# A change to a kernel

A Trainium2 kernel in raw Bass. Each change is traced through the code before it is run; then its result is given, and at the end why.

## The inputs

From the reference program:

~~~python
D_MODEL = 1024
BATCH = 1
SEQ = 512
DEPTH = 1
HEAD_DIM = 64
A_HEADS = D_MODEL // (2 * HEAD_DIM)
A_KV_HEADS = max(1, A_HEADS // 4)
A_WINDOW = 128
B_HEADS = D_MODEL // (2 * HEAD_DIM)
B_PATTERNS = ((128, 1), (512, 4), (2048, 16))
BLOCK = 128
ROPE_THETA = 10000.0
EPS = 1e-6
NEG = -1e30
A_WIDTH = A_HEADS * HEAD_DIM
A_KV_WIDTH = A_KV_HEADS * HEAD_DIM
B_WIDTH = B_HEADS * HEAD_DIM
MIX_WIDTH = A_WIDTH + B_WIDTH
IN_SPLITS = (A_WIDTH, A_KV_WIDTH, A_KV_WIDTH, A_WIDTH, B_WIDTH, B_WIDTH, B_WIDTH, B_WIDTH)
IN_WIDTH = sum(IN_SPLITS)
DEPTH_2 = 2
GRID_W = 64
CTX_LEN = 256
D_CONV = 512
CONV_K = 31
D_SSD = 512
SSD_HEADDIM = 64
SSD_HEADS = D_SSD // SSD_HEADDIM
SSD_GROUPS = 2
SSD_STATE = 128
SSD_CONV_K = 5
SSD_CHUNK = 128
D_BC = SSD_GROUPS * SSD_STATE
D_XBC = D_SSD + 2 * D_BC
D_MIX = D_CONV + D_SSD
D_IN = 2 * D_CONV + D_SSD + D_XBC + 2 * SSD_HEADS
MOE_GROUPS = 4
MOE_PER_GROUP = 4
N_EXPERTS = MOE_GROUPS * MOE_PER_GROUP
MOE_TOPK = 2
EXPERT_FF = 256
def setup_inputs(seed=0):
    out = dict(first_inputs(seed))
    for name, value in second_inputs(seed + 1).items():
        if name != "x":
            out[name + "_2"] = value
    return out
def setup_inputs(seed=0):
    import zlib
    import numpy as np
    out = dict(_drawn_inputs(seed))
    spreads = {}
    factors = {'q_norm_a': 5.551,
     'k_norm_a': 6.275,
     'sinks_a': 8.0,
     'q_norm_b': 5.507,
     'k_norm_b': 5.838,
     'ctx_2': 3.477,
     'c_ctx_2': 3.358,
     'g_mix_2': 5.319,
     'g_ffn_2': 4.681,
     'conv_b_2': 5.504,
     'conv_ln_g_2': 8.0,
     'conv_ln_b_2': 8.0,
     'ssd_conv_b_2': 5.42,
     'd_skip_2': 200.0,
     'ssd_norm_g_2': 7.756,
     'b_router_group_2': 8.0,
     'b_router_expert_2': 8.0,
     'g_final_2': 22.812}
    for name, (base, spread) in spreads.items():
        noise = np.random.default_rng([zlib.crc32(name.encode()), seed]).standard_normal(out[name].shape)
        drawn = base * np.exp(spread * noise) if base else spread * noise
        out[name] = jnp.asarray(drawn.astype(out[name].dtype))
    for name, factor in factors.items():
        out[name] = (out[name] * factor).astype(out[name].dtype)
    return out
~~~

## The kernel

This version passes the check below. Parts that the changes do not touch are left out, as marked.

~~~python
import concourse.bass as bass
from concourse import mybir
from contextlib import ExitStack
F32 = mybir.dt.float32
ALU = mybir.AluOpType
ACT = mybir.ActivationFunctionType
AX = mybir.AxisListType
P = 128
D = 1024
KC = D // P
SEQ, CTX = 512, 256
NXT, NCT = SEQ // P, CTX // P
NT = NXT + NCT
TOK = SEQ + CTX
EPS, LN_EPS = 1e-6, 1e-5
HD = 64
# ... lines 17 to 23 left out
CK, SK = 31, 5
DC = DS = 512
SH = 8
# ... lines 27 to 31 left out
C_ID, C_LE, C_LT, C_GE, C_GT, C_ONE = (P * n for n in range(6))
# ... lines 33 to 39 left out
V_L = 24
V_LN = 40
B_QK, B_SK, B_DTB, B_AL, B_DS, B_BR, B_GF = 0, 256, 264, 296, 328, 344, 384
NB = B_GF + D
NEVER = -1 << 30
class Mark:
    def __init__(self, sem, count, loop):
        self.sem, self.count, self.loop = sem, count, loop
    def value(self):
        if self.loop is None:
            return self.count
        return self.loop.value(self.sem, self.count)
class Loop:
# ... lines 53 to 70 left out
    def ahead(self, lane, less):
        return Mark(lane.sem, -less, self)
# ... lines 73 to 76 left out
        self.loop, self.sem, self.count = loop, sem, count
# ... lines 78 to 83 left out
class Lane:
    def __init__(self, book, eng, sem, by=1):
        self.book, self.eng, self.sem, self.by, self.count = book, eng, sem, by, 0
# ... lines 87 to 89 left out
    def mark(self, inst):
        inst.then_inc(self.sem, self.by)
        loop = self.book.loop
        if loop is None:
            self.count += self.by
            return Mark(self.sem, self.count, None)
        k = self.sem.name
        loop.local[k] = loop.local.get(k, 0) + self.by
        return Mark(self.sem, loop.local[k], loop)
    def last(self):
        loop = self.book.loop
        if loop is None:
            return Mark(self.sem, self.count, None)
        return Mark(self.sem, loop.local.get(self.sem.name, 0), loop)
    def need(self, *marks):
        best = {}
        todo = list(marks)
        while todo:
            m = todo.pop(0)
            if m is None:
                continue
            if isinstance(m, (list, tuple)):
                todo = list(m) + todo
                continue
            k = (m.sem.name, id(m.loop) if m.loop is not None and m.loop.i is not None else None)
            size = m.count if k[1] else m.value()
            if k not in best or best[k][0] < size:
                best[k] = (size, m)
        for (name, in_loop), (size, m) in best.items():
            if in_loop:
                if self.seen.get((name, in_loop), NEVER) >= size:
                    continue
                self.seen[name, in_loop] = size
            else:
                if self.seen.get(name, 0) >= size or size <= 0:
                    continue
                if self.book.loop is None:
                    self.seen[name] = size
            self.eng.wait_ge(m.sem, m.value())
def stage(nc, name):
    pass
def program(nc, ins, out, known):
    book = Book(known)
    ctx = ExitStack()
    with ctx:
        def sem(name):
            return ctx.enter_context(nc.semaphore(name))
        pe = Lane(book, nc.tensor, sem("pe_done"))
        dve = Lane(book, nc.vector, sem("dve_done"))
        act = Lane(book, nc.scalar, sem("act_done"))
        pool = Lane(book, nc.gpsimd, sem("pool_done"))
        sp = nc.sync
        PE, DVE, ACTE, POOL = nc.tensor, nc.vector, nc.scalar, nc.gpsimd
        lanes = [pe, dve, act, pool]
        spl = Lane(book, nc.sync, sem("sync_done"))
# ... lines 145 to 162 left out
        def phase(name=""):
            stage(nc, name)
            marks = [x.last() for x in lanes]
            for x in lanes:
                x.need(*marks)
        sb = ctx.enter_context(nc.sbuf_tensor("arena", [P, 53200], F32))
        top = [0]
        def place(n):
            at = top[0]
            top[0] += n
            return at
        def view(at, *dims):
            n = 1
            for d in dims:
                n *= d
            v = sb[:, at:at + n]
            if len(dims) == 2:
                v = v.rearrange("p (a b) -> p a b", b=dims[1])
            elif len(dims) == 3:
                v = v.rearrange("p (a b c) -> p a b c", b=dims[1], c=dims[2])
            return v
        NSLOT = 4
        SLOT = KC * 512
        ring_at = place(NSLOT * SLOT)
        resid = view(place(NT * D), NT, D)
        const = view(place(NCONST), NCONST)
        vec = view(place(5 * P), 5 * P)
        bc = view(place(NB), NB)
        mods = view(place(LAYERS * 48 * 2), LAYERS, 48, 2)
        router = view(place(LAYERS * KC * 20), LAYERS, KC, 20)
        gate_at = place(2 * D)
        gates = view(gate_at, 2, D)
        stat_at = place(1024)
        zone = top[0]
        ident = const[:, C_ID:C_ID + P]
        ones = const[:, C_ONE:C_ONE + P]
# ... lines 199 to 205 stand in the diff
            return n
# ... lines 207 to 215 stand in the diff
            dst = slot_view(n, width)
            return dst, slot_full[n].mark(sp.dma_start(dst, src.rearrange("(k p) n -> p k n", p=P))), n
        tok_dram = [nc.dram_tensor(f"tokens{l}", (SEQ if l == LAYERS - 1 else TOK, D), F32, kind="Internal").ap() for l in range(LAYERS)]
        out_dram = [nc.dram_tensor(f"expert_out{l}", (NE * BLOCKS[l] * P, D), F32, kind="Internal").ap() for l in range(LAYERS)]
        tok_stored = Lane(book, None, sem("tokens_stored"), 16)
# ... lines 221 to 226 left out
        def load(dst, src):
            nc.scalar.dma_start(dst, src).then_inc(s_small, 16)
# ... lines 229 to 236 left out
        for l in range(LAYERS):
            at = V_L + l * V_LN
# ... lines 239 to 245 left out
        def load_bc(at, src):
            n = src.shape[-1]
            load(bc[:, at:at + n], src.partition_broadcast(P))
        for n, name in enumerate(("q_norm_a", "k_norm_a", "q_norm_b", "k_norm_b")):
            load_bc(B_QK + n * HD, ins[name][0])
        load_bc(B_SK, ins["sinks_a"][0])
        for l in range(LAYERS):
            load_bc(B_DTB + l * 16, ins["dt_bias_2"][l].rearrange("a h -> (a h)"))
            load_bc(B_AL + l * 16, ins["a_log_2"][l].rearrange("a h -> (a h)"))
            load_bc(B_DS + l * 8, ins["d_skip_2"][l])
            load_bc(B_BR + l * 20, ins["b_router_group_2"][l])
# ... lines 257 to 263 stand in the diff
            x.need(m_small)
        nrow = [V_L + 2 * V_LN, 96, 4 * CK, 4 * CK, 80]
        b = bank()
        for g in range(4):
            m = pe.mark(PE.transpose(psum[b][:, g * P:g * P + nrow[g]], rows[0:nrow[g], g, :], ident[0:nrow[g], 0:nrow[g]]))
        b2 = bank()
        m2 = pe.mark(PE.transpose(psum[b2][:, 0:nrow[4]], rows[0:nrow[4], 4, :], ident[0:nrow[4], 0:nrow[4]]))
        dve.need(m)
        for g in range(4):
            mv = dve.mark(DVE.tensor_copy(vec[:, g * P:g * P + nrow[g]], psum[b][:, g * P:g * P + nrow[g]]))
        dve.need(m2)
        mv = dve.mark(DVE.tensor_copy(vec[:, 4 * P:4 * P + nrow[4]], psum[b2][:, 0:nrow[4]]))
        bank_free[b] = bank_free[b2] = mv
        cvec = view(stat_at, KC, 2)
        act.need(mv)
# ... lines 279 to 303 stand in the diff
                act.need(act.last())
                act.mark(ACTE.activation(scratch, src(t), ACT.Square, accum_out=stats[:, at + t:at + t + 1]))
            a, z = at + tiles[0], at + tiles[-1] + 1
            dve.need(act.last())
            m = dve.mark(DVE.tensor_scalar(stats[:, a:z], stats[:, a:z], 1.0 / width, eps, ALU.mult, ALU.add))
# ... lines 309 to 343 left out
        def tok_product(xT, t, w, width, cols=0, start=True, stop=True, kc=KC, b=None, off=0):
            if b is None:
                b = bank()
            for k in range(kc):
                i = PE.matmul(psum[b][:, off:off + width], xT[:, k, t * P:(t + 1) * P], w[:, k, cols:cols + width],
                              start=k == 0, stop=k == kc - 1)
            return b, pe.mark(i)
        z = zone
        hT = view(z, KC, SEQ); z += KC * SEQ
# ... lines 353 to 388 left out
        def rotary(b, m, kind, heads, t, dst, dup):
            n = heads * HD
            slot = unit[0] % 3
# ... lines 392 to 419 left out
            m3 = dve.mark(DVE.tensor_tensor(r3, q3, cosg[:, kind, t:t + 1, :].to_broadcast([P, heads, HD]), ALU.mult))
            dve.need(m2, m3)
            if dup:
                m3 = dve.mark(DVE.tensor_tensor(r3, r3, c3, ALU.add))
# ... lines 424 to 428 left out
            else:
                m3 = dve.mark(DVE.tensor_tensor(r3, r3, c3, ALU.add))
            reads["crs"] = m3
            turns.append((rot, slot, m3, heads, t, dst, dup))
        def turn_heads():
            rot, slot, m3, heads, t, dst, dup = turns.pop(0)
# ... lines 435 to 450 left out
        def in_piece(c0, width, use):
            w, ready, s = fetch(ins["w_in"][0][:, c0:c0 + width], width)
# ... lines 453 to 491 left out
        on = view(tmp_at, 4, HD)
# ... lines 493 to 597 left out
        def transposed(src, tiles, k_of, dst, dst_k, scale=None):
# ... lines 599 to 616 left out
        transposed(mix, list(range(NXT)), KC, mT, 0)
        phase()
        for h in range(2):
            w, ready, s = fetch(ins["w_out"][0][:, h * 512:(h + 1) * 512], 512)
            pe.need(ready)
            for t in range(NXT):
                b, m = tok_product(mT, t, w, 512)
                dve.need(m)
                r = resid[:, t, h * 512:(h + 1) * 512]
# ... lines 626 to 632 stand in the diff
            streams = [(xt, 0), (ct, 1)]
            full = [(xt, 0)] if last else streams
            vl = V_L + l * V_LN
            V_GM, V_GF, V_CB, V_LG, V_LB, V_SB, V_SN = vl, vl + 8, vl + 16, vl + 20, vl + 24, vl + 28, vl + 36
            effs = view(stat_at + 256, 2, KC, 2)
# ... lines 638 to 643 left out
            def gate_rows(g0):
                for _, which in full:
                    for h in range(2):
                        b = bank()
                        for k in range(4):
                            col = mods[:, l, g0 + 4 * h + k, which:which + 1].to_broadcast([P, P])
                            i = PE.matmul(psum[b][:, k * P:(k + 1) * P], col, ident, start=True, stop=True)
                        m = pe.mark(i)
                        act.need(m)
                        bank_free[b] = act.mark(ACTE.activation(gates[:, which, h * 512:(h + 1) * 512], psum[b][:], ACT.Copy))
            z = zone
            hT = view(z, KC, TOK); h_at = z; z += KC * TOK
            sg_at = z; sg = view(z, 4, TOK); z += 4 * TOK
# ... lines 657 to 668 stand in the diff
            xbcx = view(xp_at, KC, SEQ + SK - 1)
            xbcc = view(xp_at + KC * (SEQ + SK - 1), KC, CTX + SK - 1)
            mz = pool.mark(POOL.memset(view(vc_at, 3672), 0.0))
            mz = pool.mark(POOL.memset(view(xp_at, KC * (TOK + 2 * (SK - 1))), 0.0))
            H2 = CK // 2
            H5 = SK // 2
            def feature_piece(c0, which_streams, use, nf=4):
                w, ready, s = fetch(ins["w_in_2"][l][:, c0:c0 + 128 * nf], 128 * nf)
                pe.need(ready)
                for f in range(nf):
                    for ts, which in which_streams:
                        b = bank()
                        n = len(ts) * P
                        for k in range(KC):
                            i = PE.matmul(psum[b][:, 0:n], w[:, k, f * P:(f + 1) * P], hT[:, k, ts[0] * P:ts[0] * P + n],
                                          start=k == 0, stop=k == KC - 1)
                        m = pe.mark(i)
                        use(b, m, f, ts, which, n)
                slot_free[s] = m
            def use_sig(b, m, f, ts, which, n):
                act.need(m)
                bank_free[b] = act.mark(ACTE.activation(sg[:, f, ts[0] * P:ts[0] * P + n], psum[b][:, 0:n], ACT.Sigmoid))
            def use_u(b, m, f, ts, which, n):
                dve.need(m, mz, act.last())
                s3 = sg[:, f, ts[0] * P:ts[0] * P + n]
                p3 = psum[b][:, 0:n]
                if which == 1:
                    o = v3[:, f, H2:H2 + CTX]
                elif f < 2:
                    o = v1[:, f, :, H2:H2 + GRID_W]
                    s3 = s3.rearrange("p (r c) -> p r c", c=GRID_W)
                    p3 = p3.rearrange("p (r c) -> p r c", c=GRID_W)
# ... lines 701 to 728 stand in the diff
            dta = view(stat_at + 416, NT, 16)
            e1 = view(stat_at + 512, NT, 16)
            av = view(stat_at + 608, 16)
            b = bank()
            for t in range(NT):
                for k in range(KC):
                    i = PE.matmul(psum[b][:, 16 * t:16 * t + 16], hT[:, k, t * P:(t + 1) * P], w[:, k, :],
                                  start=k == 0, stop=k == KC - 1)
            m = pe.mark(i)
            slot_free[s] = m
            dve.need(m)
            m = dve.mark(DVE.tensor_tensor(dt, psum[b][:, 0:16 * NT].rearrange("p (t n) -> p t n", n=16),
                                           bc[:, B_DTB + 16 * l:B_DTB + 16 * l + 16].unsqueeze(1).to_broadcast([P, NT, 16]), ALU.add))
            bank_free[b] = m
            act.need(m)
            m = act.mark(ACTE.activation(e1, dt, ACT.Abs))
            act.need(m)
            m = act.mark(ACTE.activation(e1, e1, ACT.Exp, scale=-1.0))
            act.need(m)
            m = act.mark(ACTE.activation(e1, e1, ACT.Ln, bias=1.0))
            ma = act.mark(ACTE.activation(av, bc[:, B_AL + 16 * l:B_AL + 16 * l + 16], ACT.Exp))
            dve.need(m)
# ... lines 751 to 773 stand in the diff
                for j in range(1, CK):
                    dve.need(m)
                    m = dve.mark(DVE.scalar_tensor_tensor(o, v1[:, c, :, j:j + GRID_W], wide(j, c), o, ALU.mult, ALU.add))
            for c in range(2):
                o = cy[:, 2 + c, 0:SEQ]
                m = dve.mark(DVE.tensor_scalar(o, v2[:, c, :], wide(H2, 2 + c), vec[:, V_CB + 2 + c:V_CB + 3 + c], ALU.mult, ALU.add))
                for d in range(1 - ROWS, ROWS):
                    if d == 0:
                        continue
# ... lines 783 to 786 left out
            if not last:
                for c in range(4):
                    o = cy[:, c, SEQ:TOK]
                    m = dve.mark(DVE.tensor_scalar(o, v3[:, c, 0:CTX], wide(0, c), vec[:, V_CB + c:V_CB + c + 1], ALU.mult, ALU.add))
# ... lines 791 to 797 stand in the diff
            for ts, which in full:
                a, n = ts[0] * P, len(ts) * P
                b = bank()
                for c in range(4):
                    i = PE.matmul(psum[b][:, 0:n], ones, cy[:, c, a:a + n], start=c == 0, stop=c == 3)
                m = pe.mark(i)
                act.need(m, dve.last())
                m = act.mark(ACTE.activation(mu[:, 0:n], psum[b][:, 0:n], ACT.Copy, scale=1.0 / DC))
                bank_free[b] = m
# ... lines 807 to 818 left out
                bank_free[b] = m
# ... lines 820 to 823 left out
                dve.need(m)
                m = dve.mark(DVE.tensor_tensor(cy[:, :, a:a + n], cy[:, :, a:a + n],
                                               rs[:, 0:n].unsqueeze(1).to_broadcast([P, 4, n]), ALU.mult))
                act.need(m)
# ... lines 828 to 865 stand in the diff
                              dta[:, :, 8 * d:8 * d + 8], start=True, stop=True)
            i = PE.matmul(psum[b][:, 192:288].rearrange("p (t h) -> p t h", h=16), ones, dta, start=True, stop=True)
            m = pe.mark(i)
            act.need(m)
            act.mark(ACTE.activation(ex, psum[b][:, 0:192].rearrange("p (k t h) -> p k t h", t=NT, h=8), ACT.Exp))
            m = act.mark(ACTE.activation(tot, psum[b][:, 192:288].rearrange("p (t h) -> p t h", h=16), ACT.Exp))
            bank_free[b] = m
# ... lines 873 to 965 stand in the diff
            dve.need(m)
            m = dve.mark(DVE.tensor_tensor(ys[:, 0:len(mt), :], ys[:, 0:len(mt), :],
                                           stats[:, 0:len(mt)].unsqueeze(2).to_broadcast([P, len(mt), DS]), ALU.mult))
            phase()
            syT = view(xp_at, 4, TOK)
            for ts, _ in full:
                transposed(ys, ts, 4, syT, 0, lambda k: vec[:, V_SN + k:V_SN + k + 1])
            phase()
            prod = view(h_at, 4, 512)
            uses = [None] * 4
            for h in range(2):
                w, ready, s = fetch(ins["w_out_2"][l][:, h * 512:(h + 1) * 512], 512)
                pe.need(ready)
                for ts, which in full:
                    for t in ts:
                        b = bank()
                        for k in range(KC):
                            src = cy[:, k, t * P:(t + 1) * P] if k < 4 else syT[:, k - 4, t * P:(t + 1) * P]
# ... lines 984 to 994 left out
            NB_ = BLOCKS[l]
# ... lines 996 to 1030 left out
            for t in mt:
                which = 0 if t < NXT else 1
# ... lines 1033 to 1071 left out
            def first_max(src, n):
                mx, oh, free = tile(n_t, 1), tile(n_t, n), tile(n_t, 1)
# ... lines 1074 to 1090 left out
            for g in range(NG):
                dst = el if g == 0 else pr
# ... lines 1093 to 1189 left out
            def pair_of_experts(lp, i, more):
                def old(key):
# ... lines 1192 to 1212 left out
                def turn(n):
                    u, k = blocks[n]
                    g, s = u * NB_ + k, n % 2
                    bs = bk(gathered[g], n=2)
# ... lines 1217 to 1264 left out
                def store(n):
                    s = n % 2
                    act.need(*use[f"y{s}"])
                    dst = out_dram[l].rearrange("(b p) d -> b p d", p=P)[slc(2 * NB_ * i + n), :, :].rearrange("b p d -> (b p) d")
# ... lines 1269 to 1312 left out
            for n, t in enumerate(mt):
                which = 0 if t < NXT else 1
# ... lines 1315 to 1335 left out
            kept = [(x, x.sem, x.count, x.seen) for x in (pe, dve, act, pool, spl)]
            spl.need(*slot_free)
            with nc.If(busiest > CAP):
                for x, nm in zip((pe, dve, act, pool, spl), ("pe", "dve", "act", "pool", "sync")):
                    x.sem, x.count, x.seen = sem(f"overflow{l}_{nm}_done"), 0, {}
                    book.sems[x.sem.name] = x.sem
                o_full = [Lane(book, None, sem(f"overflow{l}_{nm}_full"), 16) for nm in ("gu", "down")]
# ... lines 1343 to 1393 left out
                for t in mt:
                    which = 0 if t < NXT else 1
                    m = dve.mark(DVE.tensor_tensor(acc[:, t, :], acc[:, t, :], gates[:, which, :], ALU.mult))
                    dve.need(m)
                    m = dve.mark(DVE.tensor_tensor(resid[:, t, :], resid[:, t, :], acc[:, t, :], ALU.add))
                phase("overflow end")
                spl.need(pe.last())
            for n in range(8):
                bank_free[n] = None
# ... lines 1403 to 1412 stand in the diff
            sp.dma_start(out[0, t * P:(t + 1) * P, :], yo[:, t, :]).then_inc(s_out, 16)
        sp.wait_ge(s_out, 16 * NXT)
    return book.found
_NAMES = ["x", "norm_gain", "w_in", "q_norm_a", "k_norm_a", "sinks_a", "q_norm_b", "k_norm_b", "w_out", "c_2", "ctx_2",
          "c_ctx_2", "w_ada_2", "b_ada_2", "g_mix_2", "g_ffn_2", "w_in_2", "conv_w_2", "conv_b_2", "conv_ln_g_2",
          "conv_ln_b_2", "ssd_conv_w_2", "ssd_conv_b_2", "dt_bias_2", "a_log_2", "d_skip_2", "ssd_norm_g_2",
          "w_out_2", "w_router_group_2", "b_router_group_2", "w_router_expert_2", "b_router_expert_2", "w_gate_2",
          "w_up_2", "w_down_2", "g_final_2"]
# ... lines 1421 to 1444 left out
def kernel(**inputs):
# ... lines 1446 to 1451 left out
    for _ in range(2):
        nc = bacc.Bacc("TRN2", target_bir_lowering=False, num_devices=1)
        ins = {n: nc.dram_tensor("in_" + n, a.shape, mybir.dt.from_np(a.dtype), kind="ExternalInput").ap()
# ... lines 1455 to 1459 left out
~~~

## The check

Each version is built for the chip and then run in the instruction-level simulator with its race detector on. The run must end, and the outputs must be finite and agree with the reference within bounds. A version can fail by a data race, a semaphore race, a deadlock, NaN or inf, wrong values, a read of memory that it has not written, or a refusal by the build. The simulator fills memory that was never written with NaN and refuses most reads of bytes that still belong to an earlier tile.

## Change 1, to the kernel above

~~~diff
--- before.py
+++ after.py
@@ -199,7 +199,10 @@
         psum = [ctx.enter_context(nc.psum_tensor(f"psum{n}", [P, 512], F32)) for n in range(8)]
         bank_free = [None] * 8
         turn = [0]
+        banks_held = set()
         def bank():
+            while turn[0] % 8 in banks_held:
+                turn[0] += 1
             n = turn[0] % 8
             turn[0] += 1
             pe.need(bank_free[n])
@@ -207,9 +210,12 @@
         slot_full = [Lane(book, None, sem(f"slot_full{n}"), 16) for n in range(NSLOT)]
         slot_free = [None] * NSLOT
         slot_turn = [0]
+        held = set()
         def slot_view(n, width):
             return sb[:, ring_at + n * SLOT:ring_at + n * SLOT + KC * width].rearrange("p (k n) -> p k n", n=width)
         def fetch(src, width):
+            while slot_turn[0] % NSLOT in held:
+                slot_turn[0] += 1
             n = slot_turn[0] % NSLOT
             slot_turn[0] += 1
             spl.need(slot_free[n])
@@ -257,7 +263,6 @@
             load_bc(B_BR + l * 20 + 4, ins["b_router_expert_2"][l])
             load(router[:, l, :, 0:4], ins["w_router_group_2"][l].rearrange("(k p) n -> p k n", p=P))
             load(router[:, l, :, 4:20], ins["w_router_expert_2"][l].rearrange("(k p) n -> p k n", p=P))
-        load_bc(B_GF, ins["g_final_2"])
         load(resid[:, NXT:NT, :], ins["ctx_2"][0].rearrange("(t p) d -> p t d", p=P))
         m_small = Mark(s_small, small[0], None)
         for x in lanes:
@@ -279,25 +284,42 @@
         for j, at in enumerate((V_C, V_CC)):
             m_cvec = act.mark(ACTE.activation(cvec[:, :, j], vec[:, at:at + KC], ACT.Silu))
         phase()
-        def ada_piece(l, n):
-            w, ready, s = fetch(ins["w_ada_2"][l][:, n * 512:(n + 1) * 512], 512)
-            pe.need(ready)
+        arow = [bc[:, B_GF + n * 512:B_GF + (n + 1) * 512] for n in range(2)]
+        arow_free = [None] * 2
+        ada_late = []
+        def ada_turn():
+            l, n, s, m = ada_late.pop(0)
             b = bank()
+            pe.need(m)
             for f in range(4):
-                for k in range(KC):
-                    i = PE.matmul(psum[b][:, 2 * f:2 * f + 2], w[:, k, f * P:(f + 1) * P], cvec[:, k, :],
-                                  start=k == 0, stop=k == KC - 1)
-            m = pe.mark(i)
-            slot_free[s] = m
-            dve.need(m)
+                i = PE.transpose(psum[b][:, 2 * f:2 * f + 2], arow[s][0:2, f * P:(f + 1) * P], ident[0:2, 0:2])
+            arow_free[s] = pe.mark(i)
+            dve.need(arow_free[s])
             bias = vec[:, P + l * 48 + 4 * n:P + l * 48 + 4 * n + 4].unsqueeze(2).to_broadcast([P, 4, 2])
             bank_free[b] = dve.mark(DVE.tensor_tensor(
                 mods[:, l, 4 * n:4 * n + 4, :], psum[b][:, 0:8].rearrange("p (f j) -> p f j", j=2), bias, ALU.add))
+        def ada_piece(l, n):
+            w, ready, slot = fetch(ins["w_ada_2"][l][:, n * 512:(n + 1) * 512], 512)
+            pe.need(ready)
+            b = bank()
+            for k in range(KC):
+                i = PE.matmul(psum[b][0:2, :], cvec[:, k, :], w[:, k, :], start=k == 0, stop=k == KC - 1)
+            m = pe.mark(i)
+            slot_free[slot] = m
+            s = n % 2
+            act.need(m, arow_free[s])
+            m = act.mark(ACTE.activation(arow[s][0:2, :], psum[b][0:2, :], ACT.Copy))
+            bank_free[b] = m
+            if ada_late:
+                ada_turn()
+            ada_late.append((l, n, s, m))
         ada_todo = [(l, n) for l in range(LAYERS) for n in range(12)]
         def some_ada(n):
             for _ in range(n):
                 if ada_todo:
                     ada_piece(*ada_todo.pop(0))
+                    if not ada_todo or ada_todo[0][1] == 0:
+                        ada_turn()
         stats = view(stat_at + 16, 96)
         def rms_rows(tiles, width, src, scratch, at=0, eps=EPS):
             for t in tiles:
@@ -626,7 +648,6 @@
                 bank_free[b] = dve.mark(DVE.tensor_tensor(r, r, psum[b][:], ALU.add))
             slot_free[s] = m
         phase()
-        some_ada(12)
         for l in range(LAYERS):
             last = l == LAYERS - 1
             xt, ct = list(range(NXT)), list(range(NXT, NT))
@@ -657,12 +678,12 @@
             vc_at = z; z += 3672
             zs_at = z; zs = view(z, NT, DS); z += NT * DS
             xp_at = z; z += KC * (TOK + 2 * (SK - 1))
+            t5_at = z; z += TOK
             assert z <= 53200, z
             xn = view(sg_at, NT, D)
             normed_features(streams, hT, xn,
                             lambda k, w: effs[:, 0, k, w:w + 1], lambda k, w: mods[:, l, k, w:w + 1])
-            phase()
-            gate_rows(16)
+            phase("inproj")
             v1 = view(vc_at, 2, ROWS, GRID_W + CK - 1)
             v2 = view(vc_at + 2 * ROWS * (GRID_W + CK - 1), 2, SEQ)
             v3 = view(vc_at + 2 * ROWS * (GRID_W + CK - 1) + 2 * SEQ, 4, CTX + CK - 1)
@@ -701,28 +722,13 @@
                 else:
                     o = v2[:, f - 2, :]
                 bank_free[b] = dve.mark(DVE.tensor_tensor(o, p3, s3, ALU.mult))
+                u_done.append(bank_free[b])
             def use_xbc(c):
                 def f_(b, m, f, ts, which, n):
                     act.need(m, mz)
                     dst = (xbcx, xbcc)[which][:, c + f, H5:H5 + n]
-                    bank_free[b] = act.mark(ACTE.activation(dst, psum[b][:, 0:n], ACT.Copy))
+                    bank_free[b] = xbc_in[c + f, which] = act.mark(ACTE.activation(dst, psum[b][:, 0:n], ACT.Copy))
                 return f_
-            feature_piece(512, full, use_sig)
-            feature_piece(0, full, use_u)
-            w, ready, s = fetch(ins["w_in_2"][l][:, 1024:1536], 512)
-            pe.need(ready)
-            for ts, which in full:
-                for t in ts:
-                    b, m = tok_product(hT, t, w, 512)
-                    act.need(m)
-                    bank_free[b] = act.mark(ACTE.activation(zs[:, t, :], psum[b][:], ACT.Silu))
-            slot_free[s] = m
-            feature_piece(1536, streams, use_xbc(0))
-            if last:
-                feature_piece(2048, streams, use_xbc(4), nf=2)
-                feature_piece(2304, full, use_xbc(6), nf=2)
-            else:
-                feature_piece(2048, streams, use_xbc(4))
             w, ready, s = fetch(ins["w_in_2"][l][:, 2560:2576], 16)
             pe.need(ready)
             dt = view(stat_at + 320, NT, 16)
@@ -751,23 +757,29 @@
             m = dve.mark(DVE.scalar_tensor_tensor(dt, dt, 0.0, e1, ALU.max, ALU.add))
             dve.need(m, ma)
             m = dve.mark(DVE.scalar_tensor_tensor(dta, dt, -1.0, av.unsqueeze(1).to_broadcast([P, NT, 16]), ALU.mult, ALU.mult))
-            phase()
-            xbc = view(h_at, KC, TOK)
-            def taps5(src, c, n, o):
-                cw = lambda j: vec[:, 4 * P + 40 * l + 8 * j + c:4 * P + 40 * l + 8 * j + c + 1]
-                m = dve.mark(DVE.tensor_scalar(o, src[:, c, 0:n], cw(0), vec[:, V_SB + c:V_SB + c + 1], ALU.mult, ALU.add))
-                for j in range(1, SK):
-                    dve.need(m)
-                    m = dve.mark(DVE.scalar_tensor_tensor(o, src[:, c, j:j + n], cw(j), o, ALU.mult, ALU.add))
-                act.need(m)
-                return act.mark(ACTE.activation(o, o, ACT.Silu))
-            for c in range(KC):
-                taps5(xbcx, c, SEQ, xbc[:, c, 0:SEQ])
-                if c < 6 or not last:
-                    taps5(xbcc, c, CTX, xbc[:, c, SEQ:TOK])
+            xbc_in, u_done = {}, []
+            feature_piece(512, full, use_sig)
+            feature_piece(0, full, use_u)
+            m_u = u_done[-1]
+            w, ready, s = fetch(ins["w_in_2"][l][:, 1024:1536], 512)
+            pe.need(ready)
+            for ts, which in full:
+                for t in ts:
+                    b, m = tok_product(hT, t, w, 512)
+                    act.need(m)
+                    bank_free[b] = act.mark(ACTE.activation(zs[:, t, :], psum[b][:], ACT.Silu))
+            slot_free[s] = m
+            feature_piece(1536, streams, use_xbc(0))
+            if last:
+                feature_piece(2048, streams, use_xbc(4), nf=2)
+                feature_piece(2304, full, use_xbc(6), nf=2)
+            else:
+                feature_piece(2048, streams, use_xbc(4))
+            m_in = pe.last()
             cy = view(sg_at, 4, TOK)
             def wide(j, c):
                 return vec[:, (2 + l) * P + 4 * j + c:(2 + l) * P + 4 * j + c + 1]
+            dve.need(m_u, act.last())
             for c in range(2):
                 o = cy[:, c, 0:SEQ].rearrange("p (r w) -> p r w", w=GRID_W)
                 m = dve.mark(DVE.tensor_scalar(o, v1[:, c, :, 0:GRID_W], wide(0, c), vec[:, V_CB + c:V_CB + c + 1], ALU.mult, ALU.add))
@@ -791,7 +803,40 @@
                     for j in range(1, CK):
                         dve.need(m)
                         m = dve.mark(DVE.scalar_tensor_tensor(o, v3[:, c, j:j + CTX], wide(j, c), o, ALU.mult, ALU.add))
-            phase()
+            m_cy = m
+            t5 = (view(t5_at, SEQ), view(t5_at + SEQ, CTX))
+            t5_free = [None, None]
+            m_xbc = {}
+            for c in [0, 1, 2, 3, 4, 5, 6, 7]:
+                for which in range(2):
+                    if which and last and c >= 6:
+                        continue
+                    src, n = (xbcx, xbcc)[which], (SEQ, CTX)[which]
+                    cw = lambda j: vec[:, 4 * P + 40 * l + 8 * j + c:4 * P + 40 * l + 8 * j + c + 1]
+                    o = t5[which]
+                    dve.need(xbc_in[c, which], t5_free[which])
+                    m = dve.mark(DVE.tensor_scalar(o, src[:, c, 0:n], cw(0), vec[:, V_SB + c:V_SB + c + 1], ALU.mult, ALU.add))
+                    for j in range(1, SK):
+                        dve.need(m)
+                        m = dve.mark(DVE.scalar_tensor_tensor(o, src[:, c, j:j + n], cw(j), o, ALU.mult, ALU.add))
+                    act.need(m)
+                    t5_free[which] = m_xbc[c, which] = act.mark(ACTE.activation(src[:, c, 0:n], o, ACT.Silu))
+            def xb(c, t):
+                src, a = (xbcx, t * P) if t < NXT else (xbcc, (t - NXT) * P)
+                return src[:, c, a:a + P]
+            tk = view(h_at, NT, 6 * P)
+            pe.need(pe.last())
+            act.need(pe.last())
+            for c0, n in ((0, 4), (4, 2)):
+                for t in range(NT):
+                    b = bank()
+                    for j in range(n):
+                        pe.need(m_xbc[c0 + j, 0 if t < NXT else 1])
+                        i = PE.transpose(psum[b][:, j * P:(j + 1) * P], xb(c0 + j, t), ident)
+                    m = pe.mark(i)
+                    act.need(m, m_in)
+                    bank_free[b] = m_tk = act.mark(ACTE.activation(tk[:, t, c0 * P:(c0 + n) * P], psum[b][:, 0:n * P], ACT.Copy))
+            phase("layernorm")
             sqv = view(vc_at, 4, 512)
             mu = view(vc_at + 2048, 512)
             rs = view(vc_at + 2560, 512)
@@ -828,38 +873,34 @@
                 for c in range(4):
                     m = act.mark(ACTE.activation(cy[:, c, a:a + n], cy[:, c, a:a + n], ACT.Silu,
                                                  scale=vec[:, V_LG + c:V_LG + c + 1], bias=vec[:, V_LB + c:V_LB + c + 1]))
-            tk = view(xp_at, NT, 6 * P)
-            for t in range(NT):
-                for c0, n in ((0, 4), (4, 2)):
-                    b = bank()
-                    for j in range(n):
-                        i = PE.transpose(psum[b][:, j * P:(j + 1) * P], xbc[:, c0 + j, t * P:(t + 1) * P], ident)
-                    m = pe.mark(i)
-                    x = (dve, act)[t % 2]
-                    x.need(m)
-                    o, q = tk[:, t, c0 * P:(c0 + n) * P], psum[b][:, 0:n * P]
-                    bank_free[b] = x.mark(DVE.tensor_copy(o, q) if t % 2 == 0 else ACTE.activation(o, q, ACT.Copy))
-            phase()
-            za = h_at
+            phase("ssd")
+            def borrow():
+                n = slot_turn[0] % NSLOT
+                slot_turn[0] += 1
+                for x in (pool, act, dve):
+                    x.need(slot_free[n])
+                held.add(n)
+                return n
+            sets = [borrow(), borrow()]
+            def part(j, at, *dims):
+                return view(ring_at + sets[j] * SLOT + at, *dims)
+            rowf = [part(j, 0, SH, P) for j in range(2)]
+            rowb = [part(j, SH * P, SH, P) for j in range(2)]
+            em = [part(j, 2 * SH * P, SH, P) for j in range(2)]
+            xd = [part(j, 3 * SH * P, 2, DS) for j in range(2)]
+            za = h_at + NT * 6 * P
             ex = view(za, 4, NT, SH); za += 4 * NT * SH
             tot = view(za, NT, 16); za += NT * 16
-            grow = view(za, SH, P); za += SH * P
-            xw = view(za, DS); za += DS
-            hst = view(za, DS); za += DS
-            yt = view(za, DS); za += DS
-            assert za <= h_at + 4 * TOK
-            za = xp_at + NT * 6 * P
-            md = view(za, SH, P); za += SH * P
-            assert za <= 53200
-            ef = view(vc_at + 3072 - 3072, 8)
-            za = xp_at + NT * 6 * P + SH * P
-            ys_at = vc_at
-            ys = view(ys_at, NT, DS)
-            E_at = za
-            ef = view(za, SH, P); za += SH * P
-            assert za <= 53200 + 0, za
-            eb = grow
-            dt_dir = lambda t, d: dt[:, t, 8 * d:8 * d + 8]
+            sm = view(za, 2, 2, P); za += 4 * P
+            yt0 = view(za, DS); za += DS
+            assert za <= h_at + KC * TOK
+            yts = [yt0, view(t5_at, DS)]
+            hs_ = [[view(xp_at + (2 * d + j) * DS, DS) for j in range(2)] for d in range(2)]
+            assert 4 * DS <= 4 * (SEQ + SK - 1)
+            xws = [view(xp_at + KC * (SEQ + SK - 1) + d * DS, DS) for d in range(2)]
+            ys = view(vc_at, NT, DS)
+            mt = [q for ts, _ in full for q in ts]
+            h3 = lambda x: x.rearrange("p (h n) -> p h n", n=HD)
             b = bank()
             for n, (msk, d) in enumerate(((C_LE, 0), (C_GE, 1), (C_GT, 0), (C_LT, 1))):
                 i = PE.matmul(psum[b][:, 48 * n:48 * n + 48].rearrange("p (t h) -> p t h", h=8), const[:, msk:msk + P],
@@ -873,93 +914,121 @@
             dve.need(m)
             for d in range(2):
                 m_ex = dve.mark(DVE.tensor_tensor(ex[:, 2 + d, :, :], ex[:, 2 + d, :, :], dt[:, :, 8 * d:8 * d + 8], ALU.mult))
+            m_h = [dve.mark(DVE.memset(hs_[d][0], 0.0)) for d in range(2)]
+            y_at = {}
             def cst(c):
                 return const[:, c:c + P]
             def per_head(x, n):
                 return x.unsqueeze(2).to_broadcast([P, SH, n])
-            for ts, which in full:
-                for t in ts:
-                    cols = slice(t * P, (t + 1) * P)
-                    bs = bank()
-                    for g in range(2):
-                        i = PE.matmul(psum[bs][:, g * P:(g + 1) * P], xbc[:, 4 + g, cols], xbc[:, 6 + g, cols], start=True, stop=True)
-                    m_s = pe.mark(i)
-                    for d in range(2):
-                        row, colm, keep = ((C_GT, C_LE, C_LE), (C_LT, C_GE, C_GE))[d]
-                        pool.need(pe.last(), dve.last())
-                        mg = pool.mark(POOL.tensor_tensor(grow, cst(row).unsqueeze(1).to_broadcast([P, SH, P]),
-                                                          per_head(dta[:, t, 8 * d:8 * d + 8], P), ALU.mult))
-                        mm = pool.mark(POOL.tensor_tensor(md, cst(keep).unsqueeze(1).to_broadcast([P, SH, P]),
-                                                          per_head(dt_dir(t, d), P), ALU.mult))
-                        pe.need(mg)
-                        e = (ef, eb)[d]
-                        for q in range(2):
-                            b = bank()
-                            for h in range(4):
-                                i = PE.matmul(psum[b][:, h * P:(h + 1) * P], grow[:, 4 * q + h, :], cst(colm), start=True, stop=True)
-                            m = pe.mark(i)
-                            act.need(m, dve.last())
-                            if d and q == 0:
-                                hold = (b, m)
-                                continue
-                            if d:
-                                bb, _ = hold
-                                bank_free[bb] = act.mark(ACTE.activation(e[:, 0:4, :], psum[bb][:].rearrange("p (h l) -> p h l", l=P), ACT.Exp))
-                            bank_free[b] = act.mark(ACTE.activation(e[:, 4 * q:4 * q + 4, :], psum[b][:].rearrange("p (h l) -> p h l", l=P), ACT.Exp))
-                        dve.need(act.last(), mm)
-                        m = dve.mark(DVE.tensor_tensor(e, e, md, ALU.mult))
-                    dve.need(m)
-                    m = dve.mark(DVE.tensor_tensor(ef, ef, eb, ALU.add))
-                    dve.need(m, m_s)
-                    for g in range(2):
-                        m = dve.mark(DVE.tensor_tensor(ef[:, 4 * g:4 * g + 4, :], ef[:, 4 * g:4 * g + 4, :],
-                                                       psum[bs][:, g * P:(g + 1) * P].unsqueeze(1).to_broadcast([P, 4, P]), ALU.mult))
-                    bank_free[bs] = m
-                    pool.mark(POOL.tensor_tensor(ys[:, t, :].rearrange("p (h n) -> p h n", n=HD), tk[:, t, 0:DS].rearrange("p (h n) -> p h n", n=HD),
-                                                 per_head(bc[:, B_DS + 8 * l:B_DS + 8 * l + 8], HD), ALU.mult))
+            set_free, seg = [None, None], {}
+            def within_1(n):
+                t, j = mt[n], n % 2
+                pool.need(set_free[j])
+                for o, msk, d in ((rowf[j], C_GT, 0), (rowb[j], C_LT, 1)):
+                    mg = pool.mark(POOL.tensor_tensor(o, cst(msk).unsqueeze(1).to_broadcast([P, SH, P]),
+                                                      per_head(dta[:, t, 8 * d:8 * d + 8], P), ALU.mult))
+                for d in range(2):
+                    mx = pool.mark(POOL.tensor_tensor(h3(xd[j][:, d, :]), h3(tk[:, t, 0:DS]), per_head(dt[:, t, 8 * d:8 * d + 8], HD), ALU.mult))
+                y_at[t] = pool.mark(POOL.tensor_tensor(h3(ys[:, t, :]), h3(tk[:, t, 0:DS]), per_head(bc[:, B_DS + 8 * l:B_DS + 8 * l + 8], HD), ALU.mult))
+                bs = bank()
+                for g in range(2):
+                    i = PE.matmul(psum[bs][:, g * P:(g + 1) * P], xb(4 + g, t), xb(6 + g, t), start=True, stop=True)
+                m_s = pe.mark(i)
+                pe.need(mg)
+                es = []
+                for q in range(2):
                     b = bank()
-                    pe.need(m)
-                    for h in range(SH):
-                        i = PE.matmul(psum[b][:, h * HD:(h + 1) * HD], ef[:, h, :], tk[:, t, h * HD:(h + 1) * HD], start=True, stop=True)
+                    for h in range(4):
+                        o = psum[b][:, h * P:(h + 1) * P]
+                        PE.matmul(o, rowf[j][:, 4 * q + h, :], cst(C_LE), start=True, stop=False)
+                        i = PE.matmul(o, rowb[j][:, 4 * q + h, :], cst(C_GE), start=False, stop=True)
                     m = pe.mark(i)
-                    dve.need(m, pool.last())
-                    bank_free[b] = dve.mark(DVE.tensor_tensor(ys[:, t, :], ys[:, t, :], psum[b][:], ALU.add))
-            for d in range(2):
-                dve.need(pe.last())
-                m_h = dve.mark(DVE.memset(hst, 0.0))
-                order = (ct + xt) if d == 0 else (ct[::-1] + xt[::-1])
-                for t in order:
-                    cols = slice(t * P, (t + 1) * P)
-                    if t in [q for ts, _ in full for q in ts]:
+                    act.need(m, set_free[j])
+                    bank_free[b] = act.mark(ACTE.activation(em[j][:, 4 * q:4 * q + 4, :], psum[b][:].rearrange("p (h l) -> p h l", l=P), ACT.Exp))
+                banks_held.add(bs)
+                seg[n] = (bs, m_s, act.last(), mx)
+            def within_2(n):
+                t, j = mt[n], n % 2
+                bs, m_s, m_e, mx = seg[n]
+                dve.need(m_s)
+                for d, keep in ((0, C_LE), (1, C_GE)):
+                    m = dve.mark(DVE.tensor_tensor(sm[:, d, :, :], psum[bs][:, 0:2 * P].rearrange("p (g l) -> p g l", l=P),
+                                                   cst(keep).unsqueeze(1).to_broadcast([P, 2, P]), ALU.mult))
+                bank_free[bs] = m
+                banks_held.discard(bs)
+                dve.need(m, m_e)
+                for d, o in ((0, rowf[j]), (1, rowb[j])):
+                    m = dve.mark(DVE.tensor_tensor(o.rearrange("p (g h) l -> p g h l", g=2), em[j].rearrange("p (g h) l -> p g h l", g=2),
+                                                   sm[:, d, :, :].unsqueeze(2).to_broadcast([P, 2, 4, P]), ALU.mult))
+                b = bank()
+                pe.need(m, mx)
+                for h in range(SH):
+                    o = psum[b][:, h * HD:(h + 1) * HD]
+                    PE.matmul(o, rowf[j][:, h, :], xd[j][:, 0, h * HD:(h + 1) * HD], start=True, stop=False)
+                    i = PE.matmul(o, rowb[j][:, h, :], xd[j][:, 1, h * HD:(h + 1) * HD], start=False, stop=True)
+                m = pe.mark(i)
+                set_free[j] = m
+                dve.need(m, y_at[t])
+                bank_free[b] = y_at[t] = dve.mark(DVE.tensor_tensor(ys[:, t, :], ys[:, t, :], psum[b][:], ALU.add))
+            order = [ct + xt, ct[::-1] + xt[::-1]]
+            xw_free, yt_free = [None, None], [None, None]
+            h_read = [[None, None], [None, None]]
+            def across(n):
+                for d in range(2):
+                    t = order[d][n]
+                    old, new = hs_[d][n % 2], hs_[d][1 - n % 2]
+                    b2 = None
+                    if n < NT - 1:
+                        pool.need(m_ex, xw_free[d])
+                        mw = pool.mark(POOL.tensor_tensor(h3(xws[d]), h3(tk[:, t, 0:DS]), per_head(ex[:, 2 + d, t, :], HD), ALU.mult))
+                        b2 = bank()
+                        pe.need(mw)
+                        for g in range(2):
+                            i = PE.matmul(psum[b2][:, g * 256:(g + 1) * 256], tk[:, t, DS + g * P:DS + (g + 1) * P], xws[d][:, g * 256:(g + 1) * 256], start=True, stop=True)
+                        m_st = xw_free[d] = pe.mark(i)
+                    if t in mt:
                         b = bank()
-                        pe.need(m_h)
+                        pe.need(m_h[d])
                         for g in range(2):
-                            i = PE.matmul(psum[b][:, g * 256:(g + 1) * 256], xbc[:, 6 + g, cols], hst[:, g * 256:(g + 1) * 256], start=True, stop=True)
+                            i = PE.matmul(psum[b][:, g * 256:(g + 1) * 256], xb(6 + g, t), old[:, g * 256:(g + 1) * 256], start=True, stop=True)
                         m = pe.mark(i)
-                        dve.need(m, m_ex)
-                        m = dve.mark(DVE.tensor_tensor(yt.rearrange("p (h n) -> p h n", n=HD), psum[b][:].rearrange("p (h n) -> p h n", n=HD),
-                                                       per_head(ex[:, d, t, :], HD), ALU.mult))
+                        h_read[d][n % 2] = m
+                        dve.need(m, m_ex, yt_free[d])
+                        m = dve.mark(DVE.tensor_tensor(h3(yts[d]), h3(psum[b][:]), per_head(ex[:, d, t, :], HD), ALU.mult))
                         bank_free[b] = m
-                        dve.need(m)
-                        m = dve.mark(DVE.tensor_tensor(ys[:, t, :], ys[:, t, :], yt, ALU.add))
-                    if t == order[-1]:
+                        later.append((d, t, m))
+                    if n < NT - 1:
+                        dve.need(m_h[d], h_read[d][1 - n % 2])
+                        m = dve.mark(DVE.tensor_tensor(h3(new), h3(old), per_head(tot[:, t, 8 * d:8 * d + 8], HD), ALU.mult))
+                        dve.need(m, m_st)
+                        m_h[d] = bank_free[b2] = dve.mark(DVE.tensor_tensor(new, new, psum[b2][:], ALU.add))
+                        later.append((d, -1, None))
+                for d, t, m in later:
+                    if t < 0:
                         continue
-                    pool.need(m_ex, pe.last())
-                    mw = pool.mark(POOL.tensor_tensor(xw.rearrange("p (h n) -> p h n", n=HD), tk[:, t, 0:DS].rearrange("p (h n) -> p h n", n=HD),
-                                                      per_head(ex[:, 2 + d, t, :], HD), ALU.mult))
-                    b = bank()
-                    pe.need(mw)
-                    for g in range(2):
-                        i = PE.matmul(psum[b][:, g * 256:(g + 1) * 256], tk[:, t, DS + g * P:DS + (g + 1) * P], xw[:, g * 256:(g + 1) * 256], start=True, stop=True)
-                    m = pe.mark(i)
-                    dve.need(m, m_h)
-                    m = dve.mark(DVE.tensor_tensor(hst.rearrange("p (h n) -> p h n", n=HD), hst.rearrange("p (h n) -> p h n", n=HD),
-                                                   per_head(tot[:, t, 8 * d:8 * d + 8], HD), ALU.mult))
-                    dve.need(m)
-                    m_h = dve.mark(DVE.tensor_tensor(hst, hst, psum[b][:], ALU.add))
-                    bank_free[b] = m_h
-            dve.need(dve.last())
-            mt = [q for ts, _ in full for q in ts]
+                    pool.need(m, y_at[t])
+                    y_at[t] = yt_free[d] = pool.mark(POOL.tensor_tensor(ys[:, t, :], ys[:, t, :], yts[d], ALU.add))
+                later.clear()
+            later = []
+            steps = max(len(mt) + 1, NT)
+            for n in range(len(mt) + 1):
+                if n < len(mt):
+                    within_1(n)
+                if n >= 1:
+                    within_2(n - 1)
+                if not last and n < len(mt):
+                    some_ada(1)
+            for n in range(NT):
+                across(n)
+                if not last:
+                    some_ada(1)
+            for n in range(2):
+                slot_free[sets[n]] = pe.last()
+            held.clear()
+            act.need(act.last())
+            gate_rows(16)
+            phase("ssd out")
+            yt = yt0
             m = dve.mark(DVE.tensor_tensor(ys[:, 0:len(mt), :], ys[:, 0:len(mt), :], zs[:, 0:len(mt), :], ALU.mult))
             act.need(m)
             m = rms_rows(mt, DS, lambda t: ys[:, t, :], yt)
@@ -1403,10 +1472,14 @@
             for x, s_, c_, n_ in kept:
                 x.sem, x.count, x.seen = s_, c_, n_
             assert all(x.last().value() == x.count for x in lanes)
+        s_gf = sem("final_gain_loaded")
+        spl.need(pe.last(), act.last())
+        sp.dma_start(bc[:, B_GF:B_GF + D], ins["g_final_2"].partition_broadcast(P)).then_inc(s_gf, 16)
         yo = view(zone, NXT, D)
         m = rms_rows(list(range(NXT)), D, lambda t: resid[:, t, :], yo[:, 0, :])
         dve.need(m)
         s_out = sem("out_stored")
+        dve.need(Mark(s_gf, 16, None))
         for t in range(NXT):
             m = dve.mark(DVE.scalar_tensor_tensor(yo[:, t, :], resid[:, t, :], stats[:, t:t + 1], bc[:, B_GF:B_GF + D], ALU.mult, ALU.mult))
             spl.need(m)
~~~

### Trace

1. Hunks in order.
- `bank()` skips `banks_held`; `fetch()` skips `held`.
- The early `load_bc(B_GF, ...)` is removed. `bc[:, B_GF:B_GF+1024]` becomes `arow[0..1]`.
- `ada_piece` writes `psum[b][0:2, :]`, copies to `arow`, and `ada_turn` transposes it late into `mods`.
- `some_ada(12)` before the layer loop is removed.
- `t5_at` adds TOK floats. `gate_rows(16)` moves.
- `u_done` and `xbc_in` record marks. The `dt` block moves ahead of the feature pieces, and two `phase()` calls go.
- The 5-tap convolution goes through `t5` back into `xbcx`/`xbcc`. `tk` moves to `h_at`.
- The SSD section is rewritten: two borrowed ring slots, `within_1`, `within_2`, `across`.
- The final gain loads late on `s_gf`.

2. Space. `hT` 6144, `sg` 3072, `vc` 3672, `zs` 3072, `xp` 8·776 = 6208, `t5` 768: 22936 floats. The arena stays at 53200. Before `zone`: 16384 + 6144 + NCONST + 640 + 1408 + 192 + 320 + 2048 + 1024 = 28160 + NCONST. The sum 51096 + NCONST fits if NCONST ≤ 2104; NCONST is left out, and six printed masks make 768. In `h_at`: 4608 + 192 + 96 + 512 + 512 = 5920 ≤ 6144. Each borrowed slot holds 3·1024 + 2·512 = 4096 = SLOT. `xws` take 1024 of the 2080 floats of `xbcc`.

3. Ada pieces. `act.need(m, arow_free[s])` orders the copy behind the transposes of piece n−2, issued during piece n−1. After piece 11, `ada_todo[0][1] == 0` or an empty list flushes the last turn. In layer 0, `len(mt)` = 6 gives 6 + 6 = 12 calls, which covers layer 1 if layer 0's twelve ran in the left-out attention lines. The removed `some_ada(12)` leaves that unseen. `small[0]` is not touched by the printed `load`; its counting is left out. The final load waits on `pe.last(), act.last()`, which covers both users of `arow`.

4. Is a bank handed out twice in `ada_piece`? Bank b gets `bank_free[b] = m` before `ada_turn` calls `bank()`. In `within_1`, `bs` is followed by two more banks and then held until `within_2` sets `bank_free[bs]`. In `across`, `b2` and `b` are consecutive, and `b2` is freed within the same d. No bank is reissued unfreed.

5. `cy` over `sg`. `dve.need(m_u, act.last())` covers the DVE reads of `sg` in `use_u`, the ACT writes, and the DVE writes of `v1..v3`. The memsets `mz` follow `phase("inproj")`.

6. `t5` chain. The first tap waits on `xbc_in[c, which]` and `t5_free[which]`. The Silu overwrites `src[:, c, 0:n]` after `act.need(m)` on the last tap; each tap waited for the one before, so all reads of that row are complete. In the last layer `xbc_in[6,1]` is absent and is skipped by `which and last and c >= 6`. `tk` needs c ≤ 5 only. `tk` overwrites `hT` after `act.need(pe.last())` and `m_in`, which cover the PE reads.

7. Overlaps in SSD. `hs_` fills `xp_at` 0..2047; channel 4 of `xbcx` starts at 4·516 = 2064. `xws` fills `xbcc` 0..1023; channel 4 starts at 1040. Channels 0..3 were last read by transposes before `phase("layernorm")`. `ys` over `sqv`/`mu`/`rs` follows `phase("ssd")`.

8. PSUM groups in `within_1`. For each h, `start=True` clears the bank's bits, the second matmul accumulates on its own columns, and the earlier heads are complete. The Trainium skill, "PSUM — Partial Sum Buffer", states that this clears bits and not data and that matmuls complete in program order. The sums hold. Arithmetic: the forward segment sum is zero on the backward triangle and the reverse, so one exponent serves both, masked by `sm`; `dt` moves into `xd` on the source partition.

9. Set j reuse. `within_1(2)` rewrites `rowf[0]`, `xd[0]` after `pool.need(set_free[0])`, the PE mark of `within_2(0)`. That PE work waited on the DVE mark that read `em[0]`, so `act.need(m, set_free[j])` covers `em`. In `within_2` DVE overwrites `rowf[j]` after `m_e`, which followed the PE reads. `mx` is waited on before `xd` is read.

10. Is `sm` (single buffer) rewritten safely? `within_2(0)` on DVE: write `sm` twice, `dve.need(m, m_e)`, read `sm` twice, `dve.need(m, y_at[t])` on the PE mark of the output matmuls, add. Those matmuls waited `pe.need(m, mx)` on the second `sm` reader. So the write in `within_2(1)` stands behind a wait that implies both reads finished. Closed through PE.

11. `across`, d = 0. Trip 0: `new` = `hs_[0][1]`, read `old` after `m_h[0]`. Trip 1: `new` = `hs_[0][0]`, PE read covered by `h_read[0][0]`, DVE read of trip 0 covered by `m_h[0]`, a later DVE mark. In the last layer context tiles leave `h_read` None with no PE read to guard. Trip 5 skips the state update. `tot` is read after `dve.need(m)` on the ACT mark. `xws[d]` is guarded by `xw_free[d]`, `yts[d]` by `yt_free[d]`. At n = 2, d = 0 has t = 0 and d = 1 has t = 3; Pool adds on one tile chain through `y_at[t]`. `yts[1]` over `t5` follows two phases.

12. `ex` in place. Both multiplies follow `dve.need(m)`; `m_ex` is the later mark on one counter and covers both. `dt` reads by Pool follow phases.

13. Borrowed slots. `borrow()` makes Pool, ACT and DVE wait on `slot_free[n]`. Earlier DMA writes were consumed by PE before that mark. Release is `pe.last()` after `across`, later than the `within_2(5)` matmuls, which cover Pool, ACT and DVE accesses as in step 9. Ada fetches alternate on the other two slots, each with `slot_free[slot] = m`. No wait refers to a mark issued later, so no cycle appears.

14. Did the removed `dve.need(dve.last())` matter? `phase("ssd out")` waits on every lane's last mark, including Pool's adds. `gates` is written after `act.need(act.last())`; earlier readers are a layer back, behind phases.

15. Operands. Pool touches SBUF only. Each DVE op has at most one PSUM input. The four-dimensional broadcast in `within_2` has three free dims. `cvec[:, k, :]` as a 2-column stationary operand writes partitions 0..1. `PE.matmul(..., stop=False)` pairs are N = 128 or 64. `psum[b][:, 0:8]` is fully written by four transposes.

16. Weighing. No printed line leaves a pair unordered. The riskiest new access is the rewrite of `sm`, closed only transitively by `pe.need(m, mx)` and `dve.need(m, y_at[t])`. Next come the unseen count of `some_ada` calls before layer 0 and the unseen `small[0]`. The forecast is a pass, with a data race as the likeliest alternative.

Verdict before the run: it passes the check (chance of passing: 62 in 100).

### Result

The version passed the check.

## Why change 1 passed

A near version failed with a data race:

~~~text
RaceCondition: Single-core race (core 0)
WRITE(arena) without proper synchronization with prior op WRITE(arena) that updates slot_full3 to 112, but this WRITE only waited on slot_full3 >= 96. The prior op is SDMA packets on HWDGE queue of SP (qSPDynamicHW) engines 0,1,2,3,4,5,6,7,8,9,10,11,12,13,14,15 (#29 on engine 0).
Prior Instruction I-3747 :  SP DMACopy out=[dt.float32@arena_set+12288:[[53200, 128], [512, 8], [1, 512]]] in=[dt.float32@in_w_ada_2_set+6292480:[[6144, 128], [786432, 8], [1, 512]]] queue=qSPDynamicHW mode=Copy oob_is_err=True cce_op=AluOpType.bypass single_packet=False ant_dge_precooked=True  update:S[slot_full3]+=16
[cut]
~~~

From that version to this one (the hunks that bear on the fault; 2 others are left out):

~~~diff
--- before.py
+++ after.py
@@ -200,5 +200,8 @@
         bank_free = [None] * 8
         turn = [0]
+        banks_held = set()
         def bank():
+            while turn[0] % 8 in banks_held:
+                turn[0] += 1
             n = turn[0] % 8
             turn[0] += 1
@@ -208,7 +211,10 @@
         slot_free = [None] * NSLOT
         slot_turn = [0]
+        held = set()
         def slot_view(n, width):
             return sb[:, ring_at + n * SLOT:ring_at + n * SLOT + KC * width].rearrange("p (k n) -> p k n", n=width)
         def fetch(src, width):
+            while slot_turn[0] % NSLOT in held:
+                slot_turn[0] += 1
             n = slot_turn[0] % NSLOT
             slot_turn[0] += 1
@@ -874,4 +880,5 @@
                 for x in (pool, act, dve):
                     x.need(slot_free[n])
+                held.add(n)
                 return n
             sets = [borrow(), borrow()]
@@ -939,4 +946,5 @@
                     act.need(m, set_free[j])
                     bank_free[b] = act.mark(ACTE.activation(em[j][:, 4 * q:4 * q + 4, :], psum[b][:].rearrange("p (h l) -> p h l", l=P), ACT.Exp))
+                banks_held.add(bs)
                 seg[n] = (bs, m_s, act.last(), mx)
             def within_2(n):
@@ -948,4 +956,5 @@
                                                    cst(keep).unsqueeze(1).to_broadcast([P, 2, P]), ALU.mult))
                 bank_free[bs] = m
+                banks_held.discard(bs)
                 dve.need(m, m_e)
                 for d, o in ((0, rowf[j]), (1, rowb[j])):
@@ -1016,4 +1025,5 @@
             for n in range(2):
                 slot_free[sets[n]] = pe.last()
+            held.clear()
             act.need(act.last())
             gate_rows(16)
~~~

The most exposed place is the pair of ring slots that `borrow()` lends to `rowf`, `rowb`, `em` and `xd` while `some_ada(1)` still calls `fetch` inside the SSD loops. The rule comes from the code: a lent slot stays out of the rotation until `slot_free[sets[n]] = pe.last()`. `held.add(n)`, the skip `while slot_turn[0] % NSLOT in held`, and `held.clear()` after the release keep it so.

The near version lacks these lines. With four slots taken in turn, the two borrows take a and a+1, the first two ada fetches take a+2 and a+3, and the third returns to a. Its only wait is `spl.need(slot_free[n])`, a mark from before the borrow.

The message fits: `I-3747` is an SP DMA from `in_w_ada_2` to `arena_set+12288` = 3·4096, slot 3. Its source offset 6292480 = 1024·6144 + 2·512 is piece n = 2 of layer 1, the third ada fetch after the borrows. It raises `slot_full3` to 112, and the other write waited only for 96. That write is cut from the message; it is likely a Pool, ACT or DVE write into the lent slot. SP issues that fetch behind a mark from before the borrow, so weights and SSD work tiles would overwrite each other on a chip as well (not run).

The trace in hindsight. The forecast was right. Step 13 decided it: ada fetches keep to the other two slots, though it never quoted the skip over `held`. Step 1 miscounts the barriers: only the `phase()` after `dta` goes, the one in front of the layer norm stays as `phase("layernorm")`, and `phase("ssd out")` is new. Steps 2 and 3 rested on left-out lines (NCONST, the earlier `some_ada` calls, `small[0]`); the pass settles all three. Step 4 did not count the banks between `bs` and its release. For n = 1..4 in layer 0 there are 8: two in `within_1(n)`, one in `within_2(n-1)`, two in `some_ada(1)`, three in `within_1(n+1)`. Unheld, the eighth would be `bs` again, so `banks_held` is needed. `b2` and `b` are consecutive only where no `bank()` skip intervenes, which holds in `across`.

To carry over. When a slot of a round-robin ring or a PSUM bank is kept across other calls of its allocator, count the turns until it comes round again. Check that it is skipped or that its free mark is already set by then.
